# A change to a kernel

A Trainium2 kernel in raw Bass. Each change is traced through the code before it is run; then its result is given, and at the end why.

## The inputs

From the reference program:

~~~python
D_MODEL = 1024
BATCH = 1
SEQ = 512
DEPTH = 1
N_META = 16
HEAD_DIM = 64
N_Q_HEADS = D_MODEL // HEAD_DIM
N_KV_HEADS = N_Q_HEADS // 4
Q_PER_KV = N_Q_HEADS // N_KV_HEADS
WINDOW = 128
BLOCK = 128
ATTN_WIDTH = N_Q_HEADS * HEAD_DIM
KV_WIDTH = N_KV_HEADS * HEAD_DIM
SSM_GROUP = 16
SSM_WIDTH = D_MODEL // 2
SSM_GROUPS = SSM_WIDTH // SSM_GROUP
SSM_STATE = 64
D_FF = ((8 * D_MODEL // 3 + 255) // 256) * 256
NORM_EPS = 1e-6
NEG_INF = -1e30
SPLITS = [ATTN_WIDTH, ATTN_WIDTH + KV_WIDTH, ATTN_WIDTH + 2 * KV_WIDTH,
          ATTN_WIDTH + 2 * KV_WIDTH + SSM_WIDTH,
          ATTN_WIDTH + 2 * KV_WIDTH + SSM_WIDTH + D_MODEL]
IN_WIDTH = SPLITS[-1] + D_MODEL
DEPTH_2 = 2
CHUNK = 64
Q_BLOCK = 128
PLE_DIM = 256
MLA_HEADS = 16
MLA_Q_LORA = D_MODEL // 2
MLA_KV_LORA = D_MODEL // 4
MLA_NOPE = 128
MLA_ROPE = 64
MLA_V = 128
ROPE_THETA = 10000.0
GLA_HEADS = 4
GLA_QK = D_MODEL // 2
GLA_VD = D_MODEL
GLA_DK = GLA_QK // GLA_HEADS
GLA_DV = GLA_VD // GLA_HEADS
def setup_inputs(seed=0):
    out = dict(first_inputs(seed))
    for name, value in second_inputs(seed + 1).items():
        if name != "x":
            out[name + "_2"] = value
    return out
def setup_inputs(seed=0):
    import zlib
    import numpy as np
    out = dict(_drawn_inputs(seed))
    spreads = {}
    factors = {'ffn1_norm': 7.078,
     'mix_norm': 8.0,
     'attn_sinks': 8.0,
     'ssm_a_re': 64.0,
     'ssm_a_im': 3.994,
     'ssm_log_step': 4.087,
     'ssm_b_re': 5.618,
     'ssm_b_im': 5.635,
     'ssm_c_re': 5.594,
     'ssm_c_im': 5.57,
     'ffn2_norm': 8.0,
     'final_norm': 3.138,
     'mla_q_norm_2': 8.0,
     'mla_kv_norm_2': 8.0,
     'mla_w_uq_2': 3.306,
     'mla_w_uk_2': 3.645,
     'gla_b_a_2': 6.144,
     'gla_o_norm_2': 40.145,
     'ln1_g_2': 4.588,
     'ln1_b_2': 4.424,
     'ln2_g_2': 4.331,
     'ln2_b_2': 4.477,
     'ffn_conv_b_2': 8.0,
     'ple_b_gate_2': 64.0}
    for name, (base, spread) in spreads.items():
        noise = np.random.default_rng([zlib.crc32(name.encode()), seed]).standard_normal(out[name].shape)
        drawn = base * np.exp(spread * noise) if base else spread * noise
        out[name] = __import__('jax').numpy.asarray(drawn.astype(out[name].dtype))
    for name, factor in factors.items():
        out[name] = (out[name] * factor).astype(out[name].dtype)
    return out
~~~

## The kernel

This version passes the check below. Parts that the changes do not touch are left out, as marked.

~~~python
from contextlib import ExitStack
import concourse.bass as bass
from concourse import mybir
F32 = mybir.dt.float32
F32R = mybir.dt.float32r
I32 = mybir.dt.int32
ALU = mybir.AluOpType
ACT = mybir.ActivationFunctionType
AX = mybir.AxisListType.X
MUL, ADD, SUB = ALU.mult, ALU.add, ALU.subtract
BASE = 16640
TOP = 229344
# ... lines 13 to 15 left out
NTMP = 7
# ... lines 17 to 37 left out
NOW = None
class Tally:
    def __init__(self, sem, step=1):
        self.sem, self.step = sem, step
        self.n = self.seen = 0
        self.at = {}
    def up(self, *keys):
        self.n += self.step
        for k in keys:
            self.at[k] = self.n
        return self.sem, self.step
    def wait_ge(self, e, key):
        if e is COUNTING:
            return
        value = self.n if key is NOW else self.at[key]
        if value > self.seen:
            self.seen = value
            e.wait_ge(self.sem, value)
class Steps:
    def __init__(self):
        self.live = []
    def add(self, gen):
        self.live.append(gen)
        self.push(gen)
    def push(self, gen):
        if next(gen, self) is self:
            self.live.remove(gen)
    def step(self):
        for gen in list(self.live):
            self.push(gen)
    def drain(self):
        while self.live:
            self.step()
# ... lines 71 to 99 left out
    def free(self, tally, key, *keys):
        held = key if isinstance(key, list) else [key]
        for k in held:
            self.freed[k] = tally
        return tally.up(*(("bank", k) for k in held), *keys)
class Unit:
    def __init__(self, name, load, kc, k0, c0, cols, rep, last):
        self.name, self.load, self.kc, self.k0, self.c0, self.cols = name, load, kc, k0, c0, cols
# ... lines 108 to 121 left out
def weight_plan(A):
    plan = []
    def add(name, src, kc, cols, cuts):
        plan.append((name, src, kc, cols, cuts))
# ... lines 126 to 139 left out
    def rows(name, w, c0, c1):
# ... lines 141 to 171 left out
        up = A["ffn_w_up_2"][i]
# ... lines 173 to 195 left out
    for n, c in order:
        name, _, kc, _, cuts = plan[n]
        c0, cols, rep = cuts[c]
        k0 = 0
        if rep in ("upper", "lower"):
            kc //= 2
            k0, rep = kc * (rep == "lower"), 1
# ... lines 203 to 213 left out
def program(nc, A, out):
    with ExitStack() as ctx:
        tallies = []
        def tally(name, step=1):
            tallies.append(Tally(ctx.enter_context(nc.semaphore(name)), step))
# ... lines 219 to 221 left out
        s_mm = tally("s_mm")
        s_whi, s_hi, s_fn, s_cp = (tally(n) for n in ("s_whi", "s_hi", "s_fn", "s_cp"))
        s_wlo, s_lo, s_par, s_dv = (tally(n) for n in ("s_wlo", "s_lo", "s_par", "s_dv"))
# ... lines 225 to 233 left out
        d_yq, d_yl = ([landing(f"{n}{i}") for i in range(4)] for n in ("d_yq", "d_yl"))
# ... lines 235 to 238 left out
        misc = m("misc", [128, 16])
# ... lines 240 to 243 left out
        ident = m("ident", [128, 128])
# ... lines 245 to 247 left out
        tmps = [m(f"tmp{i}", [128, 528]) for i in range(NTMP)]
        acc_at = m.at
        accs = [m("acc0", [128, 528]), m("acc1", [128, 528])]
        rbuf, mbuf = m("rbuf", [128, 528]), m("mbuf", [128, 528])
        PH = (m.at + 255) // 256 * 256
        psum = ctx.enter_context(nc.psum_tensor("ps", [128, 8, 512], F32))
        bk = Banks(8)
# ... lines 255 to 297 left out
        U = mA("U", [128, 4, T1])
        kvs_at = mA.at
        K = mA("K", [128, 2, T1])
        V = mA("V", [128, 5, 256])
# ... lines 302 to 305 left out
        W = [rbuf[:, 264 * i:264 * i + 264] for i in range(2)]
# ... lines 307 to 311 left out
        mB = Sbuf(nc, mA.at)
        Mg = mB("Mg", [128, 8, 512])
        rest = mB.at
        Q = mB("Q", [128, 4, 512])
        S4 = [mB(f"S4{i}", [128, 4, 272]) for i in range(3)]
        PT = Sbuf(nc, acc_at)("PT", [128, 3, 4, 128])
# ... lines 318 to 324 stand in the diff
        YL = mC("YL", [128, 4, 512], F32R)
        YH = Sbuf(nc, kvs_at)("YH", [128, 4, 512], F32R)
# ... lines 327 to 333 left out
        invr, cqv = misc[:, 5:6], misc[:, 8:12]
        SO, PO = [0, 128, 384, 768], [0, 512, 896, 1152]
# ... lines 336 to 340 left out
        QR, KR = tmps[0][:, 0:512], tmps[3][:, 0:512]
        KRH, KRL = (Sbuf(nc, tmp_at + 2048 * (1 + i))(n, [128, 512], F32R) for i, n in enumerate(("KRH", "KRL")))
# ... lines 343 to 349 left out
        QNL = [Sbuf(nc, at)(f"QNL{i}", [128, 512], F32R) for i, at in enumerate((acc_at + 5184, tmp_at + 3 * 2048))]
        assert mQ.at <= R1 + 12288
        VT = mL("VT", [128, 4, 256])
        SS = [mL("SS0", [128, 1280])]
# ... lines 354 to 359 left out
        tmps += [mX(f"xtmp{i}", [128, 512]) for i in range(4)]
        mp = Sbuf(nc, (mX.at + 255) // 256 * 256)
        prow = [t[:, 0:512].rearrange("p (a n) -> p a n", a=4) for t in (mbuf, mp("prow1", [128, 512]))]
# ... lines 363 to 385 left out
        scr_y = nc.dram_tensor("scr_y", (4, 128, 8, 66), F32, kind="Internal").ap()
# ... lines 387 to 390 left out
        def rows(name, ap, tile, r0, n):
# ... lines 392 to 411 left out
        def col(name, i=0):
            if name == "ffn1":
                return g1[:, i:i + 1]
            return cv[:, vbase[name] + i:vbase[name] + i + 1]
# ... lines 416 to 425 left out
        def loads(e, upto):
            for n in range(done["sp"], min(upto, len(plan))):
                _, src, kc, cols, _ = plan[n]
# ... lines 429 to 431 left out
                e.dma_start(raw[i][:, 0:kc * cols].rearrange("p (c n) -> p c n", c=kc), src).then_inc(*d_raw[i].up(n))
                done["sp"] = n + 1
        def halves_of(u):
# ... lines 435 to 437 left out
            src = v[:, x.k0:x.k0 + x.kc, x.c0:x.c0 + x.cols]
# ... lines 439 to 456 left out
        def ahead_hi(e, n):
            for u in range(done["act"], min(done["act use"] + n, len(units))):
# ... lines 459 to 462 left out
                for j, (src, h, _) in enumerate(halves_of(u)[2]):
                    e.copy(h, src).then_inc(*s_whi.up((u, j)))
# ... lines 465 to 470 left out
        def ahead_lo(e, n):
            for u in range(done["dve"], min(done["dve use"] + n, len(units))):
                for j, (src, h, l) in enumerate(halves_of(u)[2]):
                    s_whi.wait_ge(e, (u, j))
                    e.tensor_tensor(l, src, h.bitcast(F32), SUB).then_inc(*s_wlo.up(("unit", u)))
# ... lines 476 to 554 left out
        def lin_start(e, names, X, halves, keys, between, more=()):
# ... lines 556 to 607 left out
        def lin_late(e, name, X, halves, xs, keys, late, between=None):
# ... lines 609 to 627 left out
        def lin_tok(e, names, X, tiles, ncols, key, along=None):
            xh, xl, tag = X
            k0 = 0
# ... lines 631 to 647 left out
        def P(key, n=512, parts=slice(0, 128)):
            return psum[parts, bk.of[key], 0:n]
# ... lines 650 to 659 left out
        def root(e, tag, halves, scale, eps, r=rbuf, hfs=None):
            s_cst.wait_ge(e, "misc")
            for hf, (t0, n) in some(halves, hfs):
                s_mm.wait_ge(e, (tag, "ss", hf))
                e.activation(r[:, t0:t0 + n], P((tag, "ss", hf), n), ACT.Sqrt, bias=eps,
                             scale=scale).then_inc(*bk.free(s_fn, (tag, "ss", hf), (tag, "rt", hf)))
# ... lines 666 to 669 left out
        def square(e, tag, k, src, span, hfs=(0,)):
            t0, n = span
            dst = (tmps[k - 1] if k else accs[0])[:, t0:t0 + n]
            e.activation(dst, src, ACT.Square).then_inc(*s_fn.up(*((tag, "sq", k, hf) for hf in hfs)))
        def add_square(e, tag, k, span, hfs=(0,)):
            t0, n = span
            s_cst.wait_ge(e, "misc")
# ... lines 677 to 680 left out
            e.tensor_tensor(a, a, tmps[k - 1][:, t0:t0 + n], ADD).then_inc(*s_pool.up(*((tag, "acc", k, hf) for hf in hfs)))
        def scaled(tag, X, C, T, src, gname, t0=0):
            def dve_piece(e, k):
# ... lines 684 to 686 left out
                e.scalar_tensor_tensor(tp, src[:, k, 0:T], col(gname, k), rbuf[:, 0:T], MUL, MUL).then_inc(
# ... lines 688 to 691 left out
            def act(e):
                for k in range(C):
                    s_dv.wait_ge(e, (tag, "y", k))
                    e.copy(X[0][:, k, 0:T], tmps[(t0 + k) % NTMP][:, 0:T]).then_inc(*s_hi.up((tag, k)))
# ... lines 696 to 700 left out
        def gained_act(e, tag, X, k, src, gname):
            e.activation(X[0][:, k, 0:src.shape[-1]], src, ACT.Identity, scale=col(gname, k)).then_inc(
                *s_hi.up((tag, k)))
        def gained_dve(e, tag, X, k, src, gname):
            n = src.shape[-1]
            s_hi.wait_ge(e, (tag, k))
            e.scalar_tensor_tensor(X[1][:, k, 0:n], src, col(gname, k), X[0][:, k, 0:n].bitcast(F32), MUL, SUB).then_inc(
# ... lines 708 to 715 left out
        def scale_dve(e, key, dst, r, *done):
            s_mm.wait_ge(e, key)
            e.tensor_tensor(dst, P(key, dst.shape[-1]), r, MUL).then_inc(*bk.free(s_dv, key, *done))
        X1, MIX = (XH, XL, "ffn1"), (XH, XL, "mix")
        def setup_sp(e):
# ... lines 721 to 729 left out
            for tile in range(1, 4):
                for r, n, ap in vparts[tile]:
                    e.dma_start(vrows[r:r + n, tile, :], ap).then_inc(*d_vr[tile].up("rows"))
# ... lines 733 to 750 left out
        def setup_pool(e):
            e.memset(ident[:, :], 0.0).then_inc(*s_cst.up("zero"))
            s_cst.wait_ge(e, "zero")
            e.affine_select(out=ident[:, :], in_=ident[:, :], compare_op=ALU.not_equal, fill=1.0, base=0,
                            pattern=[[-1, 128]], channel_multiplier=1).then_inc(*s_cst.up("ident"))
# ... lines 756 to 764 left out
            d_vr[tile].wait_ge(e, "rows")
# ... lines 766 to 777 left out
        def setup_pe(e):
# ... lines 779 to 792 left out
            keys = [("F1", "a", 0, hf) for hf in range(2)]
# ... lines 794 to 834 left out
        def ffn_pe(e, st, names, X, halves, side, param, ends, before=None, norm=None, fed=0, shift=None, late=2):
# ... lines 836 to 863 left out
        def ffn_act(e, st, names, halves, gate, down, side, param, ends, before=None, norm=None, fed=0, late=2, shift=False):
# ... lines 865 to 895 left out
        def ffn_dve(e, st, names, halves, gate, down, side, param, ends, before=None, norm=None, fed=0, late=2, shift=False):
# ... lines 897 to 1060 left out
        def param_dve(e):
# ... lines 1062 to 1064 left out
            for s, dst in ((0, sA1), (1, sA2)):
                s_mm.wait_ge(e, ("sA", s))
                e.tensor_copy(dst[:, :, :].rearrange("p g c -> p (g c)"), P(("sA", s))).then_inc(
# ... lines 1068 to 1070 left out
            d_ls.wait_ge(e, "step")
# ... lines 1072 to 1126 left out
            s_cst.wait_ge(e, "misc")
# ... lines 1128 to 1142 left out
        def lam(t_, hq, j0, J, rev=False):
# ... lines 1144 to 1181 left out
        def sines_act(e, hq):
            cc, ph = table(hq)
            s_cst.wait_ge(e, "misc")
            s_par.wait_ge(e, ("phases", hq))
            e.activation(cc, cc, ACT.Sin).then_inc(*s_fn.up())
            e.activation(ph, ph, ACT.Sin, scale=SGN).then_inc(*s_fn.up(("sines", hq)))
# ... lines 1188 to 1271 left out
        def s5_act(e):
            yield
            for hq in range(9):
# ... lines 1275 to 1286 left out
                e.copy(bgC[:, 0:512], P(("s5t", hq))).then_inc(*bk.free(s_cp, ("s5t", hq), ("s5t", hq)))
# ... lines 1288 to 1297 left out
                e.copy(bgC[:, 0:128], P(("s5k", hq), 128)).then_inc(
# ... lines 1299 to 1325 left out
        def first_dve(e):
            param, side = Steps(), Steps()
            def norm():
# ... lines 1329 to 1331 left out
                s_dv.wait_ge(e, ("col", 0))
# ... lines 1333 to 1343 left out
        def ssm_sp(e):
# ... lines 1345 to 1351 left out
            def scan_in_loads(hq):
                i = hq % 3
                if hq > 2:
                    s_dv.wait_ge(e, ("sc", hq - 3))
# ... lines 1356 to 1361 left out
            for hq in range(8):
# ... lines 1363 to 1365 left out
                if hq > 2:
                    s_mm.wait_ge(e, ("so", hq - 3))
# ... lines 1368 to 1372 left out
        def exchanged(hq):
            if hq < 2:
                return V[:, 2 * hq:2 * hq + 2, :].rearrange("p a n -> p (a n)")
            return tmps[4 + hq % 3][:, 0:512]
# ... lines 1377 to 1383 stand in the diff
            s_pool.wait_ge(e, NOW)
            for d in (d_m0, d_m1, d_m2, d_m3):
# ... lines 1386 to 1397 left out
                    e.dma_start(UB[q][16 * j:16 * j + 16, :, :],
                                scr_u[q][:, j, :].rearrange("(g c) k -> c g k", c=16)).then_inc(*d_ub[q].up(q))
# ... lines 1400 to 1405 stand in the diff
                s_dv.wait_ge(e, ("sc", hq - 3))
            else:
                hidden_over(e)
                s_pool.wait_ge(e, "dec0")
            e.copy(dec[:, :, 1:66], sMag[:, 4 * hq:4 * hq + 4].unsqueeze(2).to_broadcast([128, 4, 65])).then_inc(
                *s_cp.up(("dec", hq)))
        def u_act(e, q):
# ... lines 1413 to 1415 left out
            s_dv.wait_ge(e, ("U", q))
            e.copy(UP[q % 2][:, :, :], U[:, q, :].rearrange("p (k j) -> p j k", j=8)).then_inc(*s_cp.up(("up", q)))
        def u_dve(e, q):
            for hf, (t0, n) in enumerate(H1):
                s_dv.wait_ge(e, ("mix", "r", hf))
                scale_dve(e, ("u", q, hf), U[:, q, t0:t0 + n], mbuf[:, t0:t0 + n], ("U", q))
# ... lines 1422 to 1429 left out
                                 start=True, stop=True)
            t.then_inc(*s_mm.up(("si", hq)))
# ... lines 1432 to 1438 stand in the diff
                s_pool.wait_ge(e, "dec0")
            if hq > 1:
                s_dv.wait_ge(e, ("sc", hq - 2))
# ... lines 1442 to 1449 left out
            if hq > 1:
                s_mm.wait_ge(e, ("so", hq - 2))
# ... lines 1452 to 1454 left out
            e.scalar_tensor_tensor(SW[:, i, :, 1:66], w3, SGN, s3, MUL, MUL).then_inc(*s_dv.up(("sc", hq)))
        def scan_out_pe(e, hq):
            q, e0, i = hq // 2, 4 * (hq % 2), hq % 2
            mm, mt = MM[hq % 3], MT[hq % 3]
            b = bk.take(e, ("so", hq))
            d_mm[hq % 3].wait_ge(e, hq)
            for g in range(4):
                o, cols = psum[:, b, 66 * g:66 * g + 66], slice(128 * g, 128 * g + 128)
                e.matmul(o, mt[:, g, :], UB[q][:, e0 + g, :], start=True, stop=False)
                s_dv.wait_ge(e, ("sc", hq))
                e.matmul(o, mm[:, 1, cols], CW[:, i, g, :], start=False, stop=False)
                t = e.matmul(o, mm[:, 2, cols], SW[:, i, g, :], start=False, stop=True)
            t.then_inc(*s_mm.up(("so", hq)))
        def scan_out_act(e, hq):
            q, e0 = hq // 2, 4 * (hq % 2)
            s_mm.wait_ge(e, ("so", hq))
            d_up[2].wait_ge(e, 2)
            d_up[3].wait_ge(e, 3)
            if q > 1:
                d_yq[q - 2].wait_ge(e, q - 2)
            e.copy(UP[q % 2][:, e0:e0 + 4, :], P(("so", hq), 264).rearrange("p (g k) -> p g k", g=4)).then_inc(
                *bk.free(s_cp, ("so", hq), ("yb", hq)))
        VT0 = [0, 16, 144, 272, 400]
        def ssm_pe(e):
# ... lines 1479 to 1484 left out
            for hq in range(8):
# ... lines 1486 to 1489 left out
                if hq == 4:
                    b = bk.take(e, "vmix")
                    for i, t0 in enumerate(VT0):
                        t = e.matmul(psum[:, b, i:i + 1], mbuf[:, t0:t0 + 128], ident[:, 0:1], start=True, stop=True)
                    t.then_inc(*s_mm.up("vmix"))
                    lin_tok(e, ("v", "v"), MIX, VT0, 256, ("v",))
                if hq == 7:
# ... lines 1497 to 1502 stand in the diff
            rms_act(e, "mix", H1, mbuf)
            u_act(e, 0)
# ... lines 1505 to 1511 left out
            for hq in range(8):
                if hq in (0, 2):
                    feed_hi(e, "k")
                if hq == 4:
                    feed_hi(e, "v")
                    feed_hi(e, "v")
                    s_dv.wait_ge(e, "vmix")
                    for i in (1, 3):
                        s_mm.wait_ge(e, ("v", i))
                        e.activation(V[:, i, :], P(("v", i), 256), ACT.Identity, scale=vmix[:, i:i + 1]).then_inc(
                            *bk.free(s_cp, ("v", i), ("V", i)))
                if hq < 6:
                    fade_act(e, hq + 2)
# ... lines 1525 to 1531 stand in the diff
            hidden_over(e)
            u_dve(e, 0)
# ... lines 1534 to 1539 left out
            for hq in range(8):
                if hq < 7:
                    scan_in_dve(e, hq + 1)
                if hq in (0, 2):
                    feed_lo(e, "k")
                    for hf, (t0, n) in enumerate(H1):
                        scale_dve(e, ("k", hq // 2, hf), K[:, hq // 2, t0:t0 + n], mbuf[:, t0:t0 + n], ("K", hq // 2))
                if hq == 4:
                    feed_lo(e, "v")
                    feed_lo(e, "v")
# ... lines 1550 to 1559 stand in the diff
            s_mm.wait_ge(e, ("so", 7))
            s_dv.wait_ge(e, ("sc", 7))
# ... lines 1562 to 1605 stand in the diff
        CHUNKS = (8, 8, 8, 7, 7, 7, 6, 6, 6, 6, 6, 6, 5, 5, 5)
        END = {15: ((), (12, 0, 3)), 16: ((12, 3, 6), (12, 6, 8)), 17: ((13, 0, 2), (13, 2, 4)), 18: ((), (13, 4, 6)),
               19: ((), (13, 6, 8))}
# ... lines 1609 to 1616 left out
        def begun(i):
            return [ALONG[u] for rest in (True, False) for u, k0, _ in pieces_of(i, rest) if k0 == 0]
        def ended(i):
            x = (pieces_of(i - 1, False) if i else []) + pieces_of(i, True)
            return [ALONG[u] for u, _, k1 in x if k1 == 8]
        def soon(i):
            return sum(k1 - k0 for _, k0, k1 in pieces_of(i, True)) < 3
        def along_pe(e, i, rest):
            for u, k0, k1 in pieces_of(i, rest):
                name, c = ALONG[u]
                lin_piece(e, name, MIX, 16, 512, (name, c, 0), 4 if (name, c) == ("gs", 1) else 3, k0, k1)
        def scores_pe(e, i):
            g, n = i // 4, i % 4
            keys = spans(n)
            for c in range(2):
                s_dv.wait_ge(e, ("K", c))
# ... lines 1633 to 1639 stand in the diff
                kk = K if g % 2 == h % 2 else KS
                lq = Q[pq:pq + 64, (h // 2) % 4, 128 * n:128 * n + 128]
                b = bk.take(e, ("sc", i, r), 4 + r)
                ntot = sum(w for _, w in keys)
                for k0, kn, o0 in [(0, ntot, 0)] if n <= 1 else [(0, 16, 0), (keys[1][0], 256, 16)]:
                    t = e.matmul(psum[:, b, o0:o0 + kn], lq, kk[pq:pq + 64, g // 2, k0:k0 + kn], start=True, stop=True)
            t.then_inc(*s_mm.up(("sc", i)))
        def softmax_dve(e, i):
            g, n = i // 4, i % 4
            ntot = 272 if n else 144
            S_, z = S4[i % 3], sst[:, i % 4, :, :]
# ... lines 1651 to 1660 stand in the diff
            e.tensor_reduce(z[:, 0, :], S_[:, :, 0:ntot], AX, ALU.max).then_inc(*s_dv.up())
            d_snk.wait_ge(e, "snk")
            s_dv.wait_ge(e, NOW)
# ... lines 1664 to 1667 left out
        def softmax_act(e, i):
            ntot = 272 if i % 4 else 144
            S_, z = S4[i % 3], sst[:, i % 4, :, :]
            s_dv.wait_ge(e, ("z", i))
            for r in range(4):
                e.activation(S_[:, r, 0:ntot], S_[:, r, 0:ntot], ACT.Exp, bias=z[:, 1, r:r + 1],
# ... lines 1674 to 1676 left out
        def normalise_dve(e, i):
            S_, z = S4[i % 3], sst[:, i % 4, :, :]
# ... lines 1679 to 1684 left out
            s0 = S0[i % 3][:, :].rearrange("p (r n) -> p r n", r=4)
            if i == 0:
                s_pool.wait_ge(e, "VB0")
            for dst, o0, o1 in ((s0[:, :, 0:16], 0, 16), (S_[:, :, 16:ntot], 16, ntot)):
                e.tensor_tensor(dst, S_[:, :, o0:o1], z[:, 6, :].unsqueeze(2).to_broadcast([128, 4, o1 - o0]),
                                MUL).then_inc(*s_dv.up(("n", i)))
        def turn_pe(e, i):
            kpos = 0
            s_dv.wait_ge(e, ("n", i))
# ... lines 1694 to 1702 stand in the diff
                        t = e.transpose(psum[:, b, o:o + 128], S4[i % 3][:, r, kpos:kpos + kn], ident[:, :])
                t.then_inc(*s_mm.up(("tr", i, ki), ("tr", i)))
                kpos += kn
        def turn_copy(e, i, on_act):
            for ki, (_, kn) in enumerate(spans(i % 4)):
                if (ki % 2 == 0) != on_act:
                    continue
# ... lines 1710 to 1718 stand in the diff
                    e.tensor_copy(dst, src).then_inc(*bk.free(s_dv, ("tr", i, ki), ("pt", i, ki)))
        def values_pe(e, i):
            g, n = i // 4, i % 4
            keys = spans(n)
            b = bk.take(e, ("pv", i))
# ... lines 1724 to 1738 stand in the diff
            s_mm.wait_ge(e, ("pv", i))
            for rr in range(2):
                c = 2 * g + rr
                mv = Mg[:, c, 128 * n:128 * n + 128]
# ... lines 1743 to 1754 stand in the diff
                s_dv.wait_ge(e, ("ga in", c))
                e.activation(Mg[:, c, :], Mg[:, c, :], ACT.Tanh, scale=0.5).then_inc(*s_fn.up(("ga", c)))
        HEAD = (("q", 0), ("q", 1), ("ga", 0), ("ga", 1))
        def window_sp(e):
            loads(e, load_of("gs"))
        def window_pool(e):
# ... lines 1761 to 1763 left out
            e.affine_select(out=mk0[:, 16:144], in_=mk0[:, 16:144], compare_op=ALU.is_gt, fill=NEG, base=0,
                            pattern=[[1, 128]], channel_multiplier=-1).then_inc(*s_pool.up("m1"))
# ... lines 1766 to 1777 stand in the diff
                if (name, c) == ("ga", 0):
                    bk.limit(3)
# ... lines 1780 to 1789 left out
                along_pe(e, i, False)
            bk.limit(8)
# ... lines 1792 to 1809 stand in the diff
                    turn_copy(e, i - 3, True)
# ... lines 1811 to 1834 stand in the diff
                if i >= 4:
                    values_dve(e, i - 4)
                for name, c in ended(i):
# ... lines 1838 to 1844 stand in the diff
                    for name, c in begun(i):
                        feed_lo(e, name)
                if 3 <= i <= 18:
                    turn_copy(e, i - 3, False)
                if soon(i):
# ... lines 1850 to 1857 stand in the diff
            for c in range(8):
                if c > 1:
# ... lines 1860 to 1864 left out
        def merge_act(e):
            s_mm.wait_ge(e, ("pv", 15))
            for q in range(4):
                s_dv.wait_ge(e, ("Y", q))
                e.copy(YH[:, q, :], U[:, q, 16:528]).then_inc(*s_hi.up(("Y", q)))
            for c in range(8):
                g1, g2 = tmps[2 * c % 6][:, 0:512], tmps[(2 * c + 1) % 6][:, 0:512]
# ... lines 1872 to 1875 left out
                e.activation(g1, g1, ACT.Tanh, scale=0.5).then_inc(*s_fn.up())
                s_mm.wait_ge(e, ("sb", c, 0))
                e.activation(g2, P(("sb", c, 0)), ACT.Tanh, scale=0.5).then_inc(
                    *bk.free(s_fn, ("sb", c, 0), ("gates", c)))
                s_dv.wait_ge(e, ("merged", c))
                e.copy(MH[:, c, :], g1).then_inc(*s_hi.up(("M", c)))
# ... lines 1882 to 1886 left out
        def merge_dve(e):
            for q in range(4):
                s_hi.wait_ge(e, ("Y", q))
                e.tensor_tensor(YL[:, q, :], U[:, q, 16:528], YH[:, q, :].bitcast(F32), SUB).then_inc(*s_lo.up(("Y", q)))
            scale_dve(e, ("gs", 1, 0), tmps[2][:, 0:512], rmix, ("gs in", 1))
            for c in range(8):
                g1, g2 = tmps[2 * c % 6][:, 0:512], tmps[(2 * c + 1) % 6][:, 0:512]
# ... lines 1894 to 1923 left out
        def positions_sp(e):
# ... lines 1925 to 1930 left out
            s_cst.wait_ge(e, "misc")
            e.dma_start(invr, A["inv_freq"]).then_inc(*d_inv.up("f"))
        def positions_pe(e):
# ... lines 1934 to 1936 left out
            s_par.wait_ge(e, "rows")
            e.transpose(psum[:, b, 0:4], prf4, ident[0:4, 0:4]).then_inc(*s_mm.up("cq"))
# ... lines 1939 to 1944 left out
        def positions_dve(e):
# ... lines 1946 to 1961 left out
            for p0 in (0, 64):
                e.tensor_scalar(SIN[p0:p0 + 32, :], SIN[p0:p0 + 32, :], -1.0, None, MUL).then_inc(*s_par.up("trig"))
# ... lines 1964 to 1969 left out
            e.tensor_copy(prf4, prow4.bitcast(I32)).then_inc(*s_par.up("rows"))
# ... lines 1971 to 2017 left out
        def rope_act(e, key):
# ... lines 2019 to 2021 left out
            for k in range(4):
                e.copy(rope_tile(key)[32 * k:32 * k + 32, :], P(key, 512, slice(32 * (k ^ 1), 32 * (k ^ 1) + 32))).then_inc(
                    *s_cp.up(("rope",) + key))
        def rope_dve(e, key, dst):
# ... lines 2026 to 2028 left out
            e.tensor_tensor(dst, P(key), COS[:, :], MUL).then_inc(*bk.free(s_dv, key))
# ... lines 2030 to 2032 left out
            e.tensor_tensor(dst, dst, s, ADD).then_inc(*s_dv.up(("rope",) + key))
# ... lines 2034 to 2053 left out
        def latent_first_act(e):
# ... lines 2055 to 2058 left out
            for c in range(2):
                s_dv.wait_ge(e, ("ck", c))
                e.activation((tmps[4] if c else accs[0])[:, 0:512], CK[:, c, :], ACT.Square).then_inc(
# ... lines 2062 to 2067 left out
            for c in range(4):
# ... lines 2069 to 2072 left out
                e.activation(qsq[c][:, 0:512], CQ[:, c, :], ACT.Square).then_inc(*s_fn.up(("xq", "sq", c)))
            s_dv.wait_ge(e, "KR")
            e.copy(KRH[:, :], KR).then_inc(*s_hi.up("KR"))
        def query_norm_act(e):
            s_mm.wait_ge(e, "qss")
            e.activation(rq, P("qss", 4), ACT.Sqrt, bias=EPS5, scale=1.0 / 512).then_inc(*bk.free(s_fn, "qss", "qrt"))
# ... lines 2079 to 2120 left out
        def queries_act(e, p):
# ... lines 2122 to 2127 left out
            for hh in range(2):
                s_mm.wait_ge(e, ("qn", p, hh, 0))
                e.copy(QNH[:, hh, :], P(("qn", p, hh, 0))).then_inc(*s_hi.up(("qn", p, hh)))
            rope_act(e, ("qr", p, 0))
            for hh in range(2):
                s_mm.wait_ge(e, ("kn", p, hh, 0))
                e.copy(KNH[:, hh, :], P(("kn", p, hh, 0))).then_inc(*s_hi.up(("kn", p, hh)))
            if p == 0:
                query_norm_act(e)
        def queries_turned_act(e, p):
            s_dv.wait_ge(e, ("rope", "qr", p, 0))
            for hh in range(2):
                rows = slice(64 * hh, 64 * hh + 64)
                e.copy(QA[rows, hh, :], QR[rows, :]).then_inc(*s_hi.up(("qr", p, hh)))
            feed_hi(e, "uk", 1 if p == 1 else 2)
        def queries_dve(e, p):
# ... lines 2144 to 2154 left out
            for hh in range(2):
                s_hi.wait_ge(e, ("kn", p, hh))
                e.tensor_tensor(KNL[:, hh, :], P(("kn", p, hh, 0)), KNH[:, hh, :].bitcast(F32), SUB).then_inc(
                    *bk.free(s_lo, ("kn", p, hh, 0), ("kn", p, hh)))
        def queries_turned_dve(e, p):
            for hh in range(2):
                rows, other = slice(64 * hh, 64 * hh + 64), slice(64 - 64 * hh, 128 - 64 * hh)
                s_hi.wait_ge(e, ("qr", p, hh))
                e.tensor_tensor(QA[other, hh, :], QR[rows, :], QA[rows, hh, :].bitcast(F32), SUB).then_inc(
                    *s_lo.up(("qr", p)))
            feed_lo(e, "uk", 1 if p == 1 else 2)
        def latent_values_pe(e, p, along=None):
# ... lines 2167 to 2169 left out
            for j in range(2):
# ... lines 2171 to 2179 left out
                t.then_inc(*s_mm.up(("uv", p, j), *([("unit", u)] if j else [])))
        def latent_values_act(e, p):
# ... lines 2182 to 2186 left out
            for j in range(2):
                s_mm.wait_ge(e, ("uv", p, j))
                e.copy(VT[:, 2 * j:2 * j + 2, :].rearrange("p a n -> p (a n)"), P(("uv", p, j))).then_inc(
# ... lines 2190 to 2202 left out
        def latent_softmax_dve(e, h):
            S_, z = SS[h % 2], zst[:, h % 2, :, :]
# ... lines 2205 to 2218 left out
        def latent_softmax_act(e, h):
            S_, z = SS[h % 2], zst[:, h % 2, :, :]
# ... lines 2221 to 2225 left out
        def latent_normalise_dve(e, h):
            S_, z = SS[h % 2], zst[:, h % 2, :, :]
# ... lines 2228 to 2234 left out
        TURN_AT = {0: 0, 1: 128, 2: 256, 3: 0}
# ... lines 2236 to 2244 left out
        def latent_turn_copy(e, h, on_act):
            for ks in TURNS:
# ... lines 2247 to 2253 left out
                for k in ks:
                    w = 512 - 128 * k
                    dst = PTm[:, PO[k]:PO[k] + w]
                    src = psum[:, bk.of[("mt", h, ks[0])], TURN_AT[k]:TURN_AT[k] + w]
# ... lines 2258 to 2262 left out
        def latent_output_pe(e, h):
            b = bk.take(e, ("mo", h))
            s_cp.wait_ge(e, ("uv", h // 2))
# ... lines 2266 to 2270 left out
        def latent_output_act(e, h):
# ... lines 2272 to 2276 left out
            e.copy(OH[:, h % 8, :], P(("mo", h))).then_inc(*s_hi.up(("o", h)))
# ... lines 2278 to 2316 left out
            def add(k, hf):
                h = in_h(k, hf)
                s_mm.wait_ge(e, ("mproj", 1, k, hf))
                s_dv.wait_ge(e, ("x10", "c", k))
                e.tensor_tensor(h, P(("mproj", 1, k, hf), 256), h, ADD).then_inc(
                    *bk.free(s_dv, ("mproj", 1, k, hf), ("h1", k, hf)))
# ... lines 2323 to 2558 left out
        def conv_gate_act(l):
            def gate(e, st, grp, c):
# ... lines 2561 to 2565 left out
                for y, ab, cc in ((yu, "a", c), (yg, "b", c + 22)):
                    s_mm.wait_ge(e, (st, ab, c, 0))
                    e.activation(y, P((st, ab, c, 0)), ACT.Identity, bias=col("cb", 44 * l + cc),
                                 scale=tap(l, 2, cc)).then_inc(*s_fn.up((st, "tap", ab, c)))
# ... lines 2570 to 2628 left out
            def add(k, hf):
                h = in_h(k, hf)
                s_mm.wait_ge(e, (st, "d", 1, k, hf))
                s_dv.wait_ge(e, (f"x2{l}", "c", k))
                e.scalar_tensor_tensor(h, P((st, "d", 1, k, hf), 256), 0.5, h, MUL, ADD).then_inc(
                    *bk.free(s_dv, (st, "d", 1, k, hf), (st + "h", k, hf)))
# ... lines 2635 to 2889 left out
        def update_pe(e, s):
# ... lines 2891 to 2895 left out
            for j in range(2):
                h = h0 + j
                for r in range(2):
                    rows = slice(64 * r, 64 * r + 64)
# ... lines 2900 to 3123 left out
            def add(k, hf=None):
                h = HV[:, k, :] if hf is None else in_h(k, hf)
                key = ("go", k, hf or 0)
                s_mm.wait_ge(e, key)
                s_pool.wait_ge(e, ("alpha", k))
                if k > 2:
                    s_dv.wait_ge(e, ("x11", "c", k))
                e.scalar_tensor_tensor(h, P(key, 512 if hf is None else 256), 0.5, h, MUL, ADD).then_inc(
                    *bk.free(s_dv, key, ("h3", k) if hf is None else ("h3", k, hf)))
# ... lines 3133 to 3274 left out
~~~

## The check

Each version is built for the chip and then run in the instruction-level simulator with its race detector on. The run must end, and the outputs must be finite and agree with the reference within bounds. A version can fail by a data race, a semaphore race, a deadlock, NaN or inf, wrong values, a read of memory that it has not written, or a refusal by the build. The simulator fills memory that was never written with NaN and refuses most reads of bytes that still belong to an earlier tile.

## Change 1, to the kernel above

~~~diff
--- before.py
+++ after.py
@@ -318,7 +318,7 @@
         mk0 = mB("mk0", [128, 272])
         sst = mB("sst", [128, 4, 8, 4])
         snk = mB("snk", [128, 16])
-        VB = mB("VB", [64, 4, 128])
+        VB = [mB("VB0", [128, 4, 128])[:, :, :], tmps[1][:, 0:512].rearrange("p (g n) -> p g n", g=4)]
         S0 = [mB(f"S0{i}", [128, 128]) for i in range(3)]
         mC = Sbuf(nc, rest)
         ML = mC("ML", [128, 8, 512], F32R)
@@ -1377,7 +1377,45 @@
         def tables_landed(e):
             for h in (5, 6, 7):
                 d_tb[h % 3].wait_ge(e, h)
-        rmix, vmix = mbuf[:, 16:528], misc[:, 5:10]
+        rmix, vmix, rsc = mbuf[:, 16:528], misc[:, 5:10], misc[:, 10:14]
+        YV, YA = (tmps[3], tmps[3], tmps[4], tmps[3]), (tmps[2], tmps[2], tmps[5], tmps[6])
+        def y_pool(e, q):
+            yv3 = YV[q].rearrange("p (j k) -> p j k", j=8)
+            if q in (1, 3):
+                s_dv.wait_ge(e, ("Yd", q // 2))
+            d_yq[q].wait_ge(e, q)
+            for g in range(8):
+                e.dma_start(yv3[16 * g:16 * g + 16, :, :],
+                            scr_y[q][:, g, :].rearrange("(j c) k -> c j k", c=16)).then_inc(*d_yl[q].up(q))
+        def y_dve(e, q):
+            yv3 = YV[q].rearrange("p (j k) -> p j k", j=8)
+            a, u = YA[q][:, :], U[:, q, :]
+            yield
+            uv = u.rearrange("p (k j) -> p j k", j=8)
+            d_yl[q].wait_ge(e, q)
+            e.scalar_tensor_tensor(uv, uv, col("ssm_d", q), yv3, MUL, ADD).then_inc(*s_dv.up(("Yd", q)))
+            yield
+            s_fn.wait_ge(e, ("Ysq", q))
+            e.tensor_scalar(a, a, 0.044715, 1.0, MUL, ADD).then_inc(*s_dv.up())
+            s_dv.wait_ge(e, NOW)
+            e.tensor_tensor(a, a, u, MUL).then_inc(*s_dv.up(("Yin", q)))
+            yield
+            s_fn.wait_ge(e, ("Yth", q))
+            e.scalar_tensor_tensor(u, a, 1.0, u, ADD, MUL).then_inc(*s_dv.up())
+            s_dv.wait_ge(e, NOW)
+            e.tensor_scalar(u, u, 0.5, None, MUL).then_inc(*s_dv.up(("Y", q)))
+        def y_act(e, q):
+            a = YA[q][:, :]
+            yield
+            s_dv.wait_ge(e, ("Yd", q))
+            if q == 1:
+                s_dv.wait_ge(e, ("Y", 0))
+            e.activation(a, U[:, q, :], ACT.Square).then_inc(*s_fn.up(("Ysq", q)))
+            yield
+            s_dv.wait_ge(e, ("Yin", q))
+            e.activation(a, a, ACT.Tanh, scale=0.7978845608028654).then_inc(*s_fn.up(("Yth", q)))
+            yield
+        ysteps = {}
         def ssm_pool(e):
             hidden_over(e)
             s_mm.wait_ge(e, ("mix", "ss", 1))
@@ -1400,6 +1438,8 @@
             for q in range(4):
                 s_cp.wait_ge(e, ("yb", 2 * q + 1))
                 e.dma_start(scr_y[q], UP[q % 2][:, :, :]).then_inc(*d_yq[q].up(q))
+                if q < 2:
+                    y_pool(e, q)
         def fade_act(e, hq):
             dec = TT[hq % 3][:, 2, :].rearrange("p (g k) -> p g k", g=4)
             if hq > 2:
@@ -1432,7 +1472,7 @@
         def scan_in_dve(e, hq):
             i = hq % 2
             cos, sin, dec = (TT[hq % 3][:, j, :] for j in range(3))
-            w, v = W[i], tmps[hq % 3][:, 0:264]
+            w, v = W[i], tmps[hq % 2][:, 0:264]
             s_mm.wait_ge(e, ("si", hq))
             s_cp.wait_ge(e, ("dec", hq))
             if hq == 0:
@@ -1497,6 +1537,7 @@
                     lin(e, HEAD[0][0], MIX, HR, HEAD[0])
                 scan_out_pe(e, hq)
         def ssm_act(e):
+            side = ysteps["act"] = Steps()
             feed_hi(e, "u")
             feed_hi(e, "u")
             tables_landed(e)
@@ -1525,7 +1566,11 @@
                 if hq == 7:
                     feed_hi(e, HEAD[0][0], 3)
                 scan_out_act(e, hq)
+                side.step()
+                if hq in (4, 6):
+                    side.add(y_act(e, hq // 2 - 2))
         def ssm_dve(e):
+            side = ysteps["dve"] = Steps()
             feed_lo(e, "u")
             feed_lo(e, "u")
             inverse(e, "mix", H1, mbuf)
@@ -1550,10 +1595,14 @@
                     s_mm.wait_ge(e, "vmix")
                     e.tensor_copy(vmix, P("vmix", 5)).then_inc(*bk.free(s_dv, "vmix", "vmix"))
                     s_dv.wait_ge(e, "vmix")
+                    e.tensor_scalar(rsc, vmix[:, 1:5], 0.125, None, MUL).then_inc(*s_dv.up("rsc"))
                     for i in (0, 2, 4):
                         s_mm.wait_ge(e, ("v", i))
                         e.tensor_scalar(V[:, i, :], P(("v", i), 256), vmix[:, i:i + 1], None, MUL).then_inc(
                             *bk.free(s_dv, ("v", i), ("V", i)))
+                side.step()
+                if hq in (4, 6):
+                    side.add(y_dve(e, hq // 2 - 2))
                 if hq == 6:
                     feed_lo(e, HEAD[0][0], 3)
         def ssm_over(e):
@@ -1562,44 +1611,6 @@
             s_cp.wait_ge(e, ("yb", 7))
             d_yq[2].wait_ge(e, 2)
             d_yq[3].wait_ge(e, 3)
-        def y_pool(e, q):
-            yv3 = tmps[3 + q % 2].rearrange("p (j k) -> p j k", j=8)
-            if q > 1:
-                s_dv.wait_ge(e, ("Yd", q - 2))
-            else:
-                s_dv.wait_ge(e, ("sc", 7))
-            d_yq[q].wait_ge(e, q)
-            for g in range(8):
-                e.dma_start(yv3[16 * g:16 * g + 16, :, :],
-                            scr_y[q][:, g, :].rearrange("(j c) k -> c j k", c=16)).then_inc(*d_yl[q].up(q))
-        def y_dve(e, q):
-            yv3 = tmps[3 + q % 2].rearrange("p (j k) -> p j k", j=8)
-            a, u = tmps[5 + q % 2][:, :], U[:, q, :]
-            yield
-            uv = u.rearrange("p (k j) -> p j k", j=8)
-            d_yl[q].wait_ge(e, q)
-            e.scalar_tensor_tensor(uv, uv, col("ssm_d", q), yv3, MUL, ADD).then_inc(*s_dv.up(("Yd", q)))
-            yield
-            s_fn.wait_ge(e, ("Ysq", q))
-            e.tensor_scalar(a, a, 0.044715, 1.0, MUL, ADD).then_inc(*s_dv.up())
-            s_dv.wait_ge(e, NOW)
-            e.tensor_tensor(a, a, u, MUL).then_inc(*s_dv.up(("Yin", q)))
-            yield
-            s_fn.wait_ge(e, ("Yth", q))
-            e.scalar_tensor_tensor(u, a, 1.0, u, ADD, MUL).then_inc(*s_dv.up())
-            s_dv.wait_ge(e, NOW)
-            e.tensor_scalar(u, u, 0.5, None, MUL).then_inc(*s_dv.up(("Y", q)))
-        def y_act(e, q):
-            a = tmps[5 + q % 2][:, :]
-            yield
-            s_dv.wait_ge(e, ("Yd", q))
-            if q > 1:
-                s_dv.wait_ge(e, ("Y", q - 2))
-            e.activation(a, U[:, q, :], ACT.Square).then_inc(*s_fn.up(("Ysq", q)))
-            yield
-            s_dv.wait_ge(e, ("Yin", q))
-            e.activation(a, a, ACT.Tanh, scale=0.7978845608028654).then_inc(*s_fn.up(("Yth", q)))
-            yield
         def spans(n):
             return [(0, 16)] + ([(16 + 128 * (n - 1), 128)] if n else []) + [(16 + 128 * n, 128)]
         ALONG = [("q" if n < 2 else "ga", 2 * g + n % 2) for g in range(1, 4) for n in range(4)] + [("gs", 0), ("gs", 1)]
@@ -1633,7 +1644,7 @@
             s_cp.wait_ge(e, "KS")
             s_dv.wait_ge(e, "KS")
             for c in (2 * g, 2 * g + 1):
-                s_dv.wait_ge(e, ("Q", c))
+                s_cp.wait_ge(e, ("Q", c))
             for r in range(4):
                 h = 4 * g + r
                 pq = 64 * (h % 2)
@@ -1651,10 +1662,11 @@
             if i > 2:
                 s_mm.wait_ge(e, ("tr", i - 3))
             s_pool.wait_ge(e, "mask")
+            s_dv.wait_ge(e, "rsc")
             s_mm.wait_ge(e, ("sc", i))
             parts = [(0, 272, mk0[:, :])] if n else [(0, 16, mk0[:, 0:16]), (16, 128, mk0[:, 144:272])]
             for j, (o0, kn, mv) in enumerate(parts):
-                d = e.scalar_tensor_tensor(S_[:, :, o0:o0 + kn], psum[:, 4:8, o0:o0 + kn], 0.125,
+                d = e.scalar_tensor_tensor(S_[:, :, o0:o0 + kn], psum[:, 4:8, o0:o0 + kn], rsc[:, n:n + 1],
                                            mv.unsqueeze(1).to_broadcast([128, 4, kn]), MUL, ADD)
             d.then_inc(*bk.free(s_dv, [("sc", i, r) for r in range(4)]))
             s_dv.wait_ge(e, NOW)
@@ -1694,9 +1706,7 @@
             for ki, (_, kn) in enumerate(spans(i % 4)):
                 b = bk.take(e, ("tr", i, ki))
                 if ki == 0:
-                    for rr in range(2):
-                        t = e.transpose(psum[0:64, b, 128 * rr:128 * rr + 128], S0[i % 3][:, 64 * rr:64 * rr + 64],
-                                        ident[:, :])
+                    t = e.transpose(psum[:, b, 0:128], S0[i % 3][:, :], ident[:, :])
                 else:
                     for r in range(4):
                         o = 128 * (2 * (r % 2) + r // 2)
@@ -1710,9 +1720,9 @@
                 if i:
                     s_mm.wait_ge(e, ("pv", i - 1))
                 s_mm.wait_ge(e, ("tr", i, ki))
-                rows, heads = (128, 4) if ki else (64, 2)
-                src = P(("tr", i, ki), 128 * heads, slice(0, rows))
-                dst = PT[0:rows, ki, 0:heads, :].rearrange("p r n -> p (r n)")
+                heads = 4 if ki else 1
+                src = P(("tr", i, ki), 128 * heads)
+                dst = PT[:, ki, 0:heads, :].rearrange("p r n -> p (r n)")
                 if on_act:
                     e.copy(dst, src).then_inc(*bk.free(s_cp, ("tr", i, ki), ("pt", i, ki)))
                 else:
@@ -1724,15 +1734,14 @@
             for v in range(5):
                 (s_cp if v % 2 else s_dv).wait_ge(e, ("V", v))
             s_dv.wait_ge(e, "VB")
-            for ki in range(len(keys)):
+            for ki, (k0, kn) in enumerate(keys[1:], 1):
                 (s_dv if ki % 2 else s_cp).wait_ge(e, ("pt", i, ki))
-            e.matmul(psum[:, b, 0:256], VB[:, g, :], PT[0:64, 0, 0:2, :].rearrange("p r n -> p (r n)"), start=True,
-                     stop=False)
-            for ki, (k0, kn) in enumerate(keys[1:], 1):
                 for odd in range(2):
-                    t = e.matmul(psum[64 * odd:64 * odd + 64, b, 0:256], V[:, (k0 - 16) // 128 + 1, 64 * g:64 * g + 64],
-                                 PT[:, ki, 2 * odd:2 * odd + 2, :].rearrange("p r n -> p (r n)"), start=False,
-                                 stop=ki == len(keys) - 1)
+                    e.matmul(psum[64 * odd:64 * odd + 64, b, 0:256], V[:, (k0 - 16) // 128 + 1, 64 * g:64 * g + 64],
+                             PT[:, ki, 2 * odd:2 * odd + 2, :].rearrange("p r n -> p (r n)"), start=ki == 1, stop=False)
+            s_cp.wait_ge(e, ("pt", i, 0))
+            for rr in range(2):
+                t = e.matmul(psum[:, b, 128 * rr:128 * rr + 128], VB[rr][:, g, :], PT[:, 0, 0, :], start=False, stop=rr == 1)
             t.then_inc(*s_mm.up(("pv", i)))
         def values_dve(e, i):
             g, n = i // 4, i % 4
@@ -1743,12 +1752,14 @@
                 s_fn.wait_ge(e, ("ga", c))
                 d = e.scalar_tensor_tensor(mv, mv, 1.0, P(("pv", i))[:, 128 * rr:128 * rr + 128], ADD, MUL)
                 d.then_inc(*(s_dv.up() if rr == 0 else bk.free(s_dv, ("pv", i), ("Mg", i))))
-        def q_ga_dve(e, name, c):
+        def q_act(e, name, c):
             if name == "q":
                 if c > 3:
                     s_mm.wait_ge(e, ("sc", 4 * (c // 2 - 2) + 3))
-                scale_dve(e, (name, c, 0), Q[:, c % 4, :], rmix, ("Q", c))
-            else:
+                s_mm.wait_ge(e, (name, c, 0))
+                e.copy(Q[:, c % 4, :], P((name, c, 0))).then_inc(*bk.free(s_cp, (name, c, 0), ("Q", c)))
+        def ga_dve(e, name, c):
+            if name == "ga":
                 scale_dve(e, (name, c, 0), Mg[:, c, :], rmix, ("ga in", c))
         def ga_act(e, name, c):
             if name == "ga":
@@ -1766,12 +1777,12 @@
             s_pool.wait_ge(e, "m1")
             e.affine_select(out=mk0[:, 144:272], in_=mk0[:, 144:272], compare_op=ALU.is_ge, fill=NEG, base=0,
                             pattern=[[-1, 128]], channel_multiplier=1).then_inc(*s_pool.up("mask"))
-            for t in [VB[:, :, :]] + [s[:, :] for s in S0]:
+            for t in VB + [s[:, :] for s in S0]:
                 e.memset(t, 0.0).then_inc(*s_pool.up("VB0"))
             sk = A["attn_sinks"]
             e.dma_start(snk[:, :], bass.AP(tensor=sk.tensor, offset=sk.offset, ap=[[0, 128], [1, 16]])).then_inc(
                 *d_snk.up("snk"))
-            for q in range(4):
+            for q in (2, 3):
                 y_pool(e, q)
         def window_pe(e):
             for name, c in HEAD[1:]:
@@ -1792,18 +1803,23 @@
         def window_act(e):
             for name, c in HEAD[1:]:
                 feed_hi(e, name)
+            s_mm.wait_ge(e, ("so", 7))
+            for name, c in HEAD[:2]:
+                q_act(e, name, c)
             ssm_over(e)
             for c in range(2):
                 s_dv.wait_ge(e, ("K", c))
             e.copy(KS[0:64, :, :], K[64:128, :, :]).then_inc(*s_cp.up("KS"))
             for name, c in HEAD:
                 ga_act(e, name, c)
-            side = Steps()
+            side = ysteps["act"]
             for i in range(20):
                 if 3 <= i <= 18 and soon(i):
                     turn_copy(e, i - 3, True)
                 if 1 <= i <= 16:
                     softmax_act(e, i - 1)
+                for name, c in ended(i):
+                    q_act(e, name, c)
                 for name, c in begun(i):
                     feed_hi(e, name)
                 if 3 <= i <= 18 and not soon(i):
@@ -1811,24 +1827,25 @@
                 for name, c in ended(i - 1) if i else ():
                     ga_act(e, name, c)
                 side.step()
-                if i in (2, 5, 8, 11):
-                    side.add(y_act(e, i // 3))
+                if i in (2, 5):
+                    side.add(y_act(e, i // 3 + 2))
             side.drain()
         def window_dve(e):
             s_mm.wait_ge(e, ("so", 7))
             for name, c in HEAD:
                 if c or name != "q":
                     feed_lo(e, name)
-                q_ga_dve(e, name, c)
+                ga_dve(e, name, c)
                 if (name, c) == ("q", 1):
                     ssm_over(e)
                     e.tensor_copy(KS[64:128, :, :], K[0:64, :, :]).then_inc(*s_dv.up("KS"))
             s_pool.wait_ge(e, "VB0")
             s_dv.wait_ge(e, ("V", 0))
-            for p0, o0 in ((0, 0), (32, 64)):
-                e.tensor_copy(VB[p0:p0 + 16, :, o0:o0 + 64], V[0:16, 0, :].rearrange("p (g n) -> p g n", g=4)).then_inc(
-                    *s_dv.up("VB"))
-            side = Steps()
+            for r in range(4):
+                o0 = 64 * (r % 2)
+                e.tensor_copy(VB[r // 2][32 * r:32 * r + 16, :, o0:o0 + 64],
+                              V[0:16, 0, :].rearrange("p (g n) -> p g n", g=4)).then_inc(*s_dv.up("VB"))
+            side = ysteps["dve"]
             for i in range(20):
                 if 1 <= i <= 16:
                     softmax_dve(e, i - 1)
@@ -1838,7 +1855,7 @@
                     if name == "gs":
                         scale_dve(e, ("gs", 0, 0), tmps[0][:, 0:512], rmix, ("gs in", 0))
                     else:
-                        q_ga_dve(e, name, c)
+                        ga_dve(e, name, c)
                 if 2 <= i <= 17:
                     normalise_dve(e, i - 2)
                 if not soon(i):
@@ -1850,8 +1867,8 @@
                     for name, c in begun(i):
                         feed_lo(e, name)
                 side.step()
-                if i in (2, 5, 8, 11):
-                    side.add(y_dve(e, i // 3))
+                if i in (2, 5):
+                    side.add(y_dve(e, i // 3 + 2))
             side.drain()
         YX, MX, X2 = (YH, YL, "Y"), (MH, ML, "M"), (XH2, XL2, "ffn2")
         def merge_pe(e):
~~~

### Trace

1. Hunks in order.
 - VB becomes two [128,4,128] views, one in mB and one in tmps[1].
 - rsc takes misc 10:14. y_pool, y_dve and y_act move up, with new tmps choices YV and YA.
 - ssm_pool calls y_pool for q 0 and 1.
 - scan_in_dve takes v = tmps[hq % 2].
 - ssm_act and ssm_dve own Steps kept in ysteps. The rsc write is added.
 - The old y functions go. scores_pe waits on s_cp for Q, and softmax_dve scales by rsc.
 - turn_pe and turn_copy use one [128,128] transpose for ki 0. values_pe is reordered.
 - q moves to ACT (q_act) and ga stays on DVE (ga_dve).
 - The window functions follow: pool memsets, y_pool for 2 and 3, VB fills over four quadrants.

2. VB bytes. The old [64,4,128] used 2048 B per partition and the new VB0 uses 2048, so mB does not grow. VB[1] needs tmps[1] from the pool memset to ("pv", 15). The scan's v last uses tmps[1] at hq 7, closed by ("sc", 7). gs goes to tmps[0] and tmps[2]. merge_act first writes tmps[1] as g2 after `s_mm.wait_ge(e, ("pv", 15))`. The three opening lines of window_pool are left out. mk0 is in the phase-B overlay, and ssm_over carries sc 7, but its call there is unseen.

3. rsc columns. Does misc 10:14 meet a live column? vmix is 5:10. cqv is 8:12 but belongs to the later latent phase. The constants' columns are left out. rsc is written after `s_dv.wait_ge(e, "vmix")`, and softmax_dve waits "rsc". VT0 is [0,16,144,272,400], so block n starts at token 16+128n, which is vmix column n+1 and rsc column n. Query tokens are the score partitions, so the per-partition scalar replaces both rmix and 0.125 exactly.

4. Meta keys. s0 has 32 columns per head, 16 used, the rest zeroed under "VB0". One transpose puts head r at rows 32r. The fill `VB[r // 2][32 * r:32 * r + 16, :, o0:o0 + 64]` puts r 0 at rows 0, half 0; r 1 at rows 32, half 64; r 2 in VB[1] at rows 64; r 3 at rows 96. Output block rr and half r%2 match the window slots 2*odd+rr. All other rows of both operands are zero. The copies have a single SBUF input, so no quadrant pair arises.

5. Accumulation. For n 0, keys[1:] has one entry, ki 1, with start=True for each half. Partitions 0-63 and 64-127 are different quadrants, and the Trainium skill's PSUM page says first_mm clears only the quadrants written, so the second start does not harm the first. Both set columns 0:256. The two meta matmuls, start=False, then add over all 128 partitions. Only rr 1 carries stop. The same page says last_mm has no observable effect. For n above 0, ki 2 has start=False and adds.

6. Waits in values_pe: ki 1 on s_dv, ki 2 and ki 0 on s_cp. turn_copy sends even ki to ACT. They match. PT reuse keeps the ("pv", i-1) wait.

7. y scratch. q 0 and 1 share tmps[3]: y_pool(1) waits Yd 0. q 3 waits Yd 1, the last reader. tmps[2] is shared by q 0 and 1: y_act(1) waits ("Y", 0), after the last read of a. q 2 takes tmps[4] and tmps[5], which exchanged() uses for hq 6 and 7. The removed sc 7 wait once protected such a tile. y_pool(2) now relies on Pool's yb waits in ssm_pool and on d_yq[2]. tmps[2] is vacated by the scan's change to modulo 2.

8. v at modulo 2: hq reuses hq-2's tile, and `s_dv.wait_ge(e, ("sc", hq - 2))` is there already, as for W.

9. Steps by hand. hq 4: both engines add y 0. hq 5: DVE Yd 0, ACT Ysq 0. hq 6: DVE Yin 0, ACT Yth 0, add y 1. hq 7: DVE Y 0 and Yd 1, ACT waits both and makes Ysq 1. Pool: store 0, loads 0, store 1, then loads 1 after Yd 0. ACT at hq 6 needs d_yq[1], issued before the Yd 0 wait, so no circle. In the window, i 0 makes Yin 1 and i 1 makes Y 1. y 2 and 3 join at i 2 and 5, and the loop's `side.step()` finishes them by i 8. U[:, 0] was copied to UP long before Yd 0, ordered through yb 1 and d_yq.

10. Q on ACT before ssm_over: q_act waits so 7. The old DVE write of Q had that same wait, and PE waited sc 7 before so 7, so DVE readers are covered too. c 4 waits sc 3 and c 6 waits sc 7 before reusing Q slots. Banks are freed through s_cp and recorded by bk.free.

11. Could ACT deadlock? Cumulative CHUNKS give q7 (unit 9) its last piece inside i 11, position 79. If that lies in the False part, ended(12) holds it. ACT at i 12 runs turn_copy(9) before q_act only if soon(12). PE's next unit, in what appears to be bank 3, and scores_pe(12) both need q_act(7). In that case soon(12) true could close a circle: tr 9 behind PE's next unit, behind Q 7, behind tr 9. The split in pieces_of is left out: three first pieces out of five give soon false, two give true. END[16] shows three then two. Nothing printed makes this circle certain.

12. An earlier trip, i 5: q4 ends at position 40 and q5 begins. softmax_act(4) needs only sc 4 from PE's iteration 4. With a first part of at least 3, turn_copy(2) follows q_act. No circle.

13. ysteps: ssm_act renews the Steps before window_act takes it, so a counting pass over the whole program leaves no stale generator.

14. Weighing: layout, scales, flags and scratch orders close. The riskiest access is VB[1] in tmps[1], closed by sc 7 in ssm_over and by the pv 15 wait. The open points are the i 12 order on ACT (deadlock) and the unseen window_pool opening. The forecast is a pass, with deadlock as the main alternative.

Verdict before the run: it passes the check (chance of passing: 69 in 100).

### Result

The version passed the check. It also gave the right result on a Trainium2 chip.

## Why change 1 passed

A near version deadlocked:

~~~text
DeadlockException: Deadlock detected!
simulate(): machine quiescent with 57 timeline(s) still parked — deadlock:
  core 0 I-15876: parked on SemWait { wait: SyncWait { sync_type: semaphore, id: 108, ant_name: Some("s_dv"), wait_mode: sem_ge_imm, wait_value: Some(276), wait_reg: None }, receive_overhead_ns: 8 }
  core 0 I-19608: parked on SemWait { wait: SyncWait { sync_type: semaphore, id: 101, ant_name: Some("s_whi"), wait_mode: sem_ge_imm, wait_value: Some(70), wait_reg: None }, receive_overhead_ns: 7 }
[cut]
~~~

From that version to this one:

~~~diff
--- before.py
+++ after.py
@@ -1601,9 +1601,9 @@
                         e.tensor_scalar(V[:, i, :], P(("v", i), 256), vmix[:, i:i + 1], None, MUL).then_inc(
                             *bk.free(s_dv, ("v", i), ("V", i)))
-                if hq == 6:
-                    feed_lo(e, HEAD[0][0], 3)
                 side.step()
                 if hq in (4, 6):
                     side.add(y_dve(e, hq // 2 - 2))
+                if hq == 6:
+                    feed_lo(e, HEAD[0][0], 3)
         def ssm_over(e):
             s_mm.wait_ge(e, ("so", 7))
~~~

The tightest place is `hq == 6`, where ACT and DVE now both advance the y work inside the scan. ACT's `side.step()` waits on `("Yin", 0)`, which DVE makes in its own `side.step()`. Only afterwards, at `hq == 7`, does ACT run `feed_hi(e, HEAD[0][0], 3)`. DVE's `feed_lo(e, HEAD[0][0], 3)` needs those high halves through `s_whi.wait_ge(e, (u, j))`.

This version runs DVE's `side.step()` before that `feed_lo`. `("Yin", 0)` is therefore signalled, ACT passes its step, splits the weights at `hq == 7`, and DVE resumes. ACT's `scan_out_act(e, 7)` is safe as well, since `scan_in_dve(e, 7)` comes earlier in DVE's `hq == 6` trip.

The near version put `feed_lo` first. DVE waited for ACT's later split while ACT waited for DVE's later `("Yin", 0)`. The message fits: I-15876 is parked on `s_dv` at 276 (likely ACT's Yin wait), and I-19608 on `s_whi` at 70 (likely DVE's `feed_lo`). It names no engines or keys, so the pairing is likely; the exchanged lines account for it.

The deciding rule comes from the code: each engine meets its waits in issue order, so two engines must not each wait for something the other issues later. In the kernel before the change this `feed_lo` was safe because no y step ran inside the scan loop.

The trace in hindsight. The forecast was right. Step 9 came closest: its trip table for the y generators is correct, and it tested the pool circle through `d_yq[1]`. It never set DVE's `feed_lo` at `hq == 6` against ACT's `feed_hi` at `hq == 7`, the order that decides the case.

Steps 11 and 12 rested on the left-out `pieces_of` and on a guessed bank. Step 2 rested on the unseen opening of `window_pool`, yet step 14 counted `sc 7` in `ssm_over` as closing `tmps[1]`. The pass settles that the circle of step 11 does not occur and that no race was reported on `tmps[1]` or `tmps[4]`.

To carry over. When work that passes values back and forth between two engines is moved into an existing loop, list each engine's waits and signals for every trip, including the weight feeds already there, and check that the two engines do not each wait for something the other issues only after its own wait.
